# A change to a kernel

A Trainium2 kernel in raw Bass. Each change is traced through the code before it is run; then its result is given, and at the end why.

## The inputs

From the reference program:

~~~python
D_MODEL = 1024
BATCH = 1
SEQ = 256
DEPTH = 2
HEAD_DIM = 64
D_MIX = D_MODEL
NSA_HEADS = (D_MIX // 2) // HEAD_DIM
NSA_KV_HEADS = 2
NSA_GROUP = NSA_HEADS // NSA_KV_HEADS
CMP_LEN = 32
CMP_STRIDE = 16
CMP_HIDDEN = 256
SLC_BLOCK = 64
SLC_TOPK = 16
WINDOW = 512
WIN_BLOCK = 128
SEL_QBLOCK = 64
N_BRANCH = 3
CONV_CH = D_MIX // 4
CONV_K = 31
RET_HEADS = (D_MIX // 4) // HEAD_DIM
RET_CHUNK = 128
ROPE_BASE = 10000.0
D_FF = ((8 * D_MODEL // 3 + 255) // 256) * 256
N_EXPERTS = 8
TOP_K = 2
MOE_BLOCK = 256
NSA_Q_W = NSA_HEADS * HEAD_DIM
NSA_KV_W = NSA_KV_HEADS * HEAD_DIM
NSA_GATE_W = NSA_HEADS * N_BRANCH
RET_W = RET_HEADS * HEAD_DIM
IN_SPLITS = (NSA_Q_W, NSA_KV_W, NSA_KV_W, NSA_KV_W, NSA_KV_W, NSA_KV_W, NSA_KV_W, NSA_GATE_W, 2 * CONV_CH, RET_W, RET_W, RET_W, RET_W)
D_IN = NSA_Q_W + 6 * NSA_KV_W + NSA_GATE_W + 2 * CONV_CH + 4 * RET_W
NEG_INF = -1e30
FORCE_SCORE = 1e9
EPS = 1e-6
kernel_name = 'hybrid_nsa_conformer_retention_moe'
def setup_inputs(seed: int = 0) -> dict:
    key = jax.random.key(seed)
    ks = jax.random.split(key, 20)
    L = DEPTH
    ND = (DEPTH + 1) // 2
    NM = DEPTH // 2
    nrm = lambda k, shape, s: jax.random.normal(k, shape, jnp.float32) * s
    return {
        'x': nrm(ks[0], (BATCH, SEQ, D_MODEL), 1.0),
        'ln_attn': 1.0 + nrm(ks[1], (L, D_MODEL), 0.1),
        'w_in': nrm(ks[2], (L, D_MODEL, D_IN), D_MODEL ** -0.5),
        'cmp_pe': nrm(ks[3], (L, 2, CMP_LEN, HEAD_DIM), 0.1),
        'cmp_w1': nrm(ks[4], (L, 2, CMP_LEN * HEAD_DIM, CMP_HIDDEN), (CMP_LEN * HEAD_DIM) ** -0.5),
        'cmp_w2': nrm(ks[5], (L, 2, CMP_HIDDEN, HEAD_DIM), CMP_HIDDEN ** -0.5),
        'conv_w': nrm(ks[6], (L, CONV_K, CONV_CH), CONV_K ** -0.5),
        'conv_b': nrm(ks[7], (L, CONV_CH), 0.02),
        'conv_ln_g': 1.0 + nrm(ks[8], (L, CONV_CH), 0.1),
        'conv_ln_b': nrm(ks[9], (L, CONV_CH), 0.02),
        'conv_pw': nrm(ks[10], (L, CONV_CH, CONV_CH), CONV_CH ** -0.5),
        'ret_gn': 1.0 + nrm(ks[11], (L, RET_W), 0.1),
        'w_out': nrm(ks[12], (L, D_MIX, D_MODEL), D_MIX ** -0.5),
        'ln_ffn': 1.0 + nrm(ks[13], (L, D_MODEL), 0.1),
        'ffn_w13': nrm(ks[14], (ND, D_MODEL, 2 * D_FF), D_MODEL ** -0.5),
        'ffn_w2': nrm(ks[15], (ND, D_FF, D_MODEL), D_FF ** -0.5),
        'router': nrm(ks[16], (NM, D_MODEL, N_EXPERTS), D_MODEL ** -0.5),
        'moe_w13': nrm(ks[17], (NM, N_EXPERTS, D_MODEL, 2 * D_FF), D_MODEL ** -0.5),
        'moe_w2': nrm(ks[18], (NM, N_EXPERTS, D_FF, D_MODEL), D_FF ** -0.5),
        'ln_final': 1.0 + nrm(ks[19], (D_MODEL,), 0.1),
    }
def setup_inputs(seed=0):
    import zlib
    import numpy as np
    out = dict(_drawn_inputs(seed))
    spreads = {}
    factors = {'conv_ln_b': 3.084}
    for name, (base, spread) in spreads.items():
        noise = np.random.default_rng([zlib.crc32(name.encode()), seed]).standard_normal(out[name].shape)
        drawn = base * np.exp(spread * noise) if base else spread * noise
        out[name] = __import__('jax').numpy.asarray(drawn.astype(out[name].dtype))
    for name, factor in factors.items():
        out[name] = (out[name] * factor).astype(out[name].dtype)
    return out
~~~

## The kernel

This version passes the check below. Parts that the changes do not touch are left out, as marked.

~~~python
from contextlib import ExitStack
import numpy as np
import concourse.bass as bass
from concourse import mybir
F32 = mybir.dt.float32
F32R = mybir.dt.float32r
I32 = mybir.dt.int32
ALU = mybir.AluOpType
ACT = mybir.ActivationFunctionType
AX = mybir.AxisListType
P = 128
D = 1024
T = 256
NT = T // P
KD = D // P
DEPTH = 2
HD = 64
HEADS = 8
HPG = 4
CMP_STRIDE, CMP_LEN, CMP_HID = 16, 32, 256
NBLK = T // CMP_STRIDE - CMP_LEN // CMP_STRIDE + 1
CB = 16
CONV_CH, CONV_K = 256, 31
NC = CONV_CH // P
RET_HEADS = 4
D_FF = 2816
FC = 256
STEPS = D_FF // FC
EXPERTS = 8
SCALE = HD ** -0.5
NEG = -1e30
EPS, LN_EPS = 1e-6, 1e-5
ARENA = 22330
SLOTS = 3
SLOT = 6144
FFN_ITEM = KD * 2 * FC + (FC // P) * D
MIX_ITEMS = (KD * 768, KD * 768, KD * 536, KD * 768, 16 * CMP_HID + 2 * P, 16 * CMP_HID + 2 * HD + 2 * CONV_CH,
             KD * 512, KD * 512)
MIX_OFF = [sum(MIX_ITEMS[:n]) * P for n in range(len(MIX_ITEMS) + 1)]
MIX_FILLS = [len([m for m in range(len(MIX_ITEMS)) if m % SLOTS == s]) for s in range(SLOTS)]
FFN_FILLS = [len([m for m in range(STEPS) if m % SLOTS == s]) for s in range(SLOTS)]
CONSTS = {}
CONST_COLS = 0
# ... lines 44 to 48 left out
PARAMS = {}
PARAM_COLS = 0
# ... lines 51 to 54 left out
UNITS = [(br, g, i, c, n) for br in range(2) for g in range(2) for i, c, n in ((0, 0, 4), (1, 0, 2), (1, 2, 2))]
CONV_PARTS = 8
MIXER = (
# ... lines 58 to 67 left out
PSUM_GROUPS = {"norm": 4, "q": 1, "ks": 1, "score": 1, "kcv": 1, "cg": 1, "ca": 1, "probT": 1, "vsw": 1, "pv": 1,
# ... lines 69 to 71 left out
BANKS = 8
LAST_READ = (("ks", 0, 0), ("ca", 0, 0), ("rqk", 1, 0), ("rvg", 1, 0), ("cmpkv", 0, 0), ("conv_pw", 0, 0),
             ("out", 0, 1), ("out", 1, 1))
LAST_STEP = [max(j for j in range(STEPS) if j % SLOTS == s) for s in range(SLOTS)]
LAST_ITEM = [max(m for m in range(len(MIX_ITEMS)) if m % SLOTS == s) for s in range(SLOTS)]
GROUP = {}
# ... lines 78 to 83 left out
def spread(ap, axis, n):
    u = ap.unsqueeze(axis)
    shape = list(u.shape)
    shape[axis] = n
    return u.broadcast_to(shape)
def hybrid_trunk_kernel(nc, x_in, consts_in, params_in, mix_in, ffn_in, moe_in, router_in, final_in, out):
    with ExitStack() as ctx:
        def sb(name, shape, dt=F32):
            return ctx.enter_context(nc.sbuf_tensor(name, shape, dt))
        def sem(name):
            return ctx.enter_context(nc.semaphore(name))
        ps = ctx.enter_context(nc.psum_tensor("ps", [P, BANKS, 512], F32))
# ... lines 96 to 105 left out
        def arena_of():
            at = [0]
            def view(name, shape):
                n = int(np.prod(shape[1:]))
                v = arena[:, at[0]:at[0] + n]
                at[0] += n
                assert at[0] <= ARENA, (name, at[0])
                dims = " ".join(f"a{i}" for i in range(1, len(shape)))
                return v.rearrange(f"p ({dims}) -> p {dims}", **{f"a{i}": shape[i] for i in range(1, len(shape))})
            return view
# ... lines 116 to 159 left out
        gT = ffn("gT", [P, 3, FC // P, P])
        logit = ffn("logit", [P, NT, EXPERTS])
        rcmp = ffn("rcmp", [P, 3, NT, EXPERTS, EXPERTS])
        rwork = ffn("rwork", [P, 4, NT, EXPERTS])
        rmax = ffn("rmax", [P, 2, NT])
        sel = ffn("sel", [P, NT, EXPERTS + 1])
        gate = ffn("gate", [P, NT, EXPERTS + 1])
        rank = ffn("rank", [P, NT, EXPERTS + 1])
        cnt = ffn("cnt", [P, EXPERTS])
        cmx = ffn("cmx", [P, 1])
        over = sb("over", [P, 1], I32)
        pick = ffn("pick", [P, NT, P])
        spill = ffn("spill", [P, NT, P])
        spillT = ffn("spillT", [P, T])
        xeT = ffn("xeT", [P, KD, P])
        ye = ffn("ye", [P, 2, 512])
        res = xn
        bank_full = [sem(f"bank_full{b}") for b in range(BANKS)]
        bank_free = [sem(f"bank_free{b}") for b in range(BANKS)]
        slot_full = [sem(f"slot_full{s}") for s in range(SLOTS)]
        s_in = sem("s_in")
        s_x = sem("s_x")
        s_zero = sem("s_zero")
        s_ss = sem("s_ss")
        s_ms = sem("s_ms")
        s_root = sem("s_root")
        s_xn = sem("s_xn")
        s_amax = sem("s_amax")
        s_exp = sem("s_exp")
        s_cs2 = sem("s_cs2")
        s_cexp = sem("s_cexp")
        s_cprob = sem("s_cprob")
        s_conv = sem("s_conv")
        s_cvar = sem("s_cvar")
        s_croot = sem("s_croot")
        s_cln = sem("s_cln")
        s_rvar = sem("s_rvar")
        s_rroot = sem("s_rroot")
        s_ret = sem("s_ret")
        s_osum = sem("s_osum")
        v_done = sem("v_done")
        a_done = sem("a_done")
        s_up = sem("s_up")
        s_silu = sem("s_silu")
        s_gated = sem("s_gated")
        s_gtp = sem("s_gtp")
        s_gT = sem("s_gT")
        s_down = sem("s_down")
        s_dense = sem("s_dense")
        s_logit = sem("s_logit")
        s_lcopy = sem("s_lcopy")
        s_m1 = sem("s_m1")
        s_rexp = sem("s_rexp")
        s_sel = sem("s_sel")
        s_rankp = sem("s_rankp")
        s_over = sem("s_over")
        s_pick = sem("s_pick")
        s_spill = sem("s_spill")
        s_gather = sem("s_gather")
        s_xeT = sem("s_xeT")
        s_spt = sem("s_spt")
        s_sptc = sem("s_sptc")
        s_ye = sem("s_ye")
        s_scat = sem("s_scat")
        s_xadd = sem("s_xadd")
        s_res = sem("s_res")
        s_out = sem("s_out")
        def const(name, n=None):
            a, w = CONSTS[name]
            return cst[:, a:a + (n or w)]
        def param(l, name):
            a, w = PARAMS[name]
            return par[:, l, a:a + w]
        ident = const("ident")
        INPUTS = 5
        def bank(l, stage, k=0, j=0):
            return ps[:, GROUP[(l, stage, k, j)][0], :]
        def full(eng, l, stage, k=0, j=0):
            b, n = GROUP[(l, stage, k, j)]
            eng.wait_ge(bank_full[b], n)
        def freed(eng, l, stage, k=0, j=0):
            b, n = GROUP[(l, stage, k, j)]
            eng.wait_ge(bank_free[b], n)
        def is_full(ins, l, stage, k=0, j=0):
            ins.then_inc(bank_full[GROUP[(l, stage, k, j)][0]], 1)
        def is_free(ins, l, stage, k=0, j=0):
            ins.then_inc(bank_free[GROUP[(l, stage, k, j)][0]], 1)
        def mix_fill(l, m):
            s = m % SLOTS
            return l * (MIX_FILLS[s] + FFN_FILLS[s]) + m // SLOTS + 1
        def ffn_base(l, s):
            return l * (MIX_FILLS[s] + FFN_FILLS[s]) + MIX_FILLS[s]
        def item(m):
            return ring[:, m % SLOTS, 0:MIX_ITEMS[m]]
        block = ctx.enter_context(nc.Block())
        @block.sync
        def _(sp):
            sp.dma_start(x[:], x_in.rearrange("(i p) d -> p i d", p=P)).then_inc(s_x, 16)
            sp.dma_start(cst[:], consts_in).then_inc(s_in, 16)
            sp.dma_start(par[:], params_in).then_inc(s_in, 16)
            def ffn_items(l, u0, tiles, src):
                for j in range(STEPS):
                    s = j % SLOTS
                    if j >= SLOTS:
                        sp.wait_ge(s_down, u0 + tiles * (j - SLOTS + 1))
                    else:
                        full(sp, l, *LAST_READ[LAST_ITEM[s]])
                        if l:
                            sp.wait_ge(s_down, u0 - STEPS + LAST_STEP[s] + 1)
                    sp.dma_start(ring[:, s, :], src(j)).then_inc(slot_full[s], 16)
            for l in range(DEPTH):
                for m, n in enumerate(MIX_ITEMS):
                    s = m % SLOTS
                    if m >= SLOTS:
                        full(sp, l, *LAST_READ[m - SLOTS])
                    elif l:
                        sp.wait_ge(s_down, NT * (LAST_STEP[s] + 1))
                    src = mix_in[l, MIX_OFF[m]:MIX_OFF[m + 1]].rearrange("(p n) -> p n", p=P)
                    sp.dma_start(item(m), src).then_inc(slot_full[s], 16)
                    if l == 0 and m == 1:
                        sp.dma_start(router[:], router_in).then_inc(s_in, 16)
                        sp.dma_start(gfin[:], final_in).then_inc(s_in, 16)
                if l == 0:
                    ffn_items(0, 0, NT, lambda j: ffn_in[j])
                else:
                    with sp.Fori(0, EXPERTS) as e:
                        ffn_items(1, NT * STEPS + e * STEPS, 1, lambda j: moe_in[e * STEPS + j])
            sp.wait_ge(s_over, 1)
            more = sp.value_load(over[0:1, 0:1], min_val=0, max_val=1)
            with sp.If(more > 0):
                with sp.Fori(0, EXPERTS) as e:
                    ffn_items(1, NT * STEPS + (EXPERTS + e) * STEPS, 1, lambda j: moe_in[e * STEPS + j])
            for i in range(NT):
                sp.wait_ge(s_res, i + 1)
                sp.dma_start(out[i * P:(i + 1) * P, :], res[:, i, :]).then_inc(s_out, 16)
            sp.wait_ge(s_out, NT * 16)
        @block.tensor
        def _(pe):
            def mm(o, lhsT, rhs, first, last):
                return nc.tensor.matmul(o, lhsT, rhs, start=first, stop=last, skip_group_check=True)
            def flip(o, a):
                return nc.tensor.transpose(o, a, ident)
            def begin(l, stage, k=0, j=0):
                b, n = GROUP[(l, stage, k, j)]
                if n > 1:
                    pe.wait_ge(bank_free[b], n - 1)
                return ps[:, b, :]
            def landed(l, m):
                pe.wait_ge(slot_full[m % SLOTS], 16 * mix_fill(l, m))
            def width_major(o, m, width, col):
                w = item(m).rearrange("p (k n) -> p k n", k=KD)
                for k in range(KD):
                    last = mm(o, w[:, k, col:col + P], hT[:, k, :], k == 0, k == KD - 1)
                return last
            def token_major(o, m, i, col, n):
                w = item(m).rearrange("p (k n) -> p k n", k=KD)
                for k in range(KD):
                    last = mm(o, hT[:, k, i * P:(i + 1) * P], w[:, k, col:col + n], k == 0, k == KD - 1)
                return last
# ... lines 319 to 533 left out
            def up(b, i, s, lhsT, half):
                w = ring[:, s, 0:KD * 2 * FC].rearrange("p (k n) -> p k n", k=KD)
                for k in range(4 * half, 4 * half + 4):
                    last = mm(ps[:, b, :], lhsT[:, k, i * P:(i + 1) * P], w[:, k, :], k == 0, k == KD - 1)
                if half:
                    last.then_inc(s_up, 1)
            def turn(b, u):
                pe.wait_ge(s_gated, u + 1)
                if not isinstance(u, int) or u > 0:
                    pe.wait_ge(s_gT, u)
                for c in range(FC // P):
                    last = flip(ps[:, 3, c * P:(c + 1) * P], gated[:, b, c * P:(c + 1) * P])
                last.then_inc(s_gtp, 1)
            def down(b, u, s, y0, first, final):
                pe.wait_ge(s_gT, u + 1)
                w = ring[:, s, KD * 2 * FC:].rearrange("p (c n) -> p c n", c=FC // P)
                for c in range(FC // P):
                    for n in range(2):
                        last = mm(ps[:, y0 + n, :], gT[:, b, c, :], w[:, c, n * 512:(n + 1) * 512],
                                  first and c == 0, final and c == FC // P - 1)
                last.then_inc(s_down, 1)
            def steps(tiles, lhsT, u0, base, before_sums=None):
                def unit(j, g, i):
                    v = j * tiles + i
                    u = u0 + v + g * (SLOTS * tiles)
                    if i == 0:
                        pe.wait_ge(slot_full[j % SLOTS], 16 * (base[j % SLOTS] + (j // SLOTS + 1) + g))
                    if not isinstance(u, int) or u > 1:
                        pe.wait_ge(s_gated, u - 1)
                    up(v % 3, i, j % SLOTS, lhsT, 0)
                    if v:
                        turn((v - 1) % 3, u - 1)
                    up(v % 3, i, j % SLOTS, lhsT, 1)
                    if v == 1 and before_sums is not None:
                        before_sums()
                    if v:
                        jp, ip = divmod(v - 1, tiles)
                        down((v - 1) % 3, u - 1, jp % SLOTS, 4 + 2 * ip, jp == 0, False)
                for j in range(2):
                    for i in range(tiles):
                        unit(j, 0, i)
                with pe.Fori(0, (STEPS - 2) // SLOTS) as g:
                    for j in range(2, 2 + SLOTS):
                        for i in range(tiles):
                            unit(j, g, i)
            def last_down(tiles, u0):
                v = tiles * STEPS - 1
                turn(v % 3, u0 + v)
                down(v % 3, u0 + v, (STEPS - 1) % SLOTS, 4 + 2 * (tiles - 1), False, True)
            def dense():
                for q in range(4):
                    freed(pe, 0, "norm", 1, q)
                steps(NT, hT, 0, [ffn_base(0, s) for s in range(SLOTS)])
                last_down(NT, 0)
            def gather(n):
                pe.wait_ge(s_pick, n + 1)
                for half in range(2):
                    for q in range(4):
                        c = 4 * half + q
                        for i in range(NT):
                            last = mm(ps[:, 6 + half, q * P:(q + 1) * P], xn[:, i, c * P:(c + 1) * P],
                                      pick[:, i, :], i == 0, i == NT - 1)
                    last.then_inc(s_gather, 1)
            def experts(rnd):
                n0 = rnd * (EXPERTS + 1)
                if rnd:
                    pe.wait_ge(s_xadd, 4 * EXPERTS)
                gather(n0)
                with pe.Fori(0, EXPERTS) as e:
                    ex = e + rnd * EXPERTS
                    ue = NT * STEPS + ex * STEPS
                    pe.wait_ge(s_xeT, 2 * (n0 + e) + 2)
                    steps(1, xeT, ue, [ffn_base(1, s) + FFN_FILLS[s] * ex for s in range(SLOTS)],
                          lambda: pe.wait_ge(s_ye, 2 * ex))
                    pe.wait_ge(s_xadd, 4 * ex)
                    gather(n0 + e + 1)
                    last_down(1, ue)
                    pe.wait_ge(s_spill, ex + 1)
                    pe.wait_ge(s_gT, ue + STEPS)
                    for i in range(NT):
                        last = flip(ps[:, 3, i * P:(i + 1) * P], spill[:, i, :])
                    last.then_inc(s_spt, 1)
                    pe.wait_ge(s_sptc, ex + 1)
                    pe.wait_ge(s_xeT, 2 * (n0 + e) + 4)
                    for i in range(NT):
                        for n in range(2):
                            if i == 0:
                                pe.wait_ge(s_ye, 2 * ex + (n + 1))
                            else:
                                pe.wait_ge(s_xadd, 4 * ex + (n + 1))
                            mm(ps[:, 6 + n, :], spillT[:, i * P:(i + 1) * P], ye[:, n, :], True, True)\
                                .then_inc(s_scat, 1)
            pe.wait_ge(s_in, INPUTS * 16 - 16)
            mixer(0)
            dense()
            mixer(1)
            for q in range(4):
                freed(pe, 1, "norm", 1, q)
            for i in range(NT):
                for k in range(KD):
                    last = mm(ps[:, 0, i * EXPERTS:(i + 1) * EXPERTS], hT[:, k, i * P:(i + 1) * P], router[:, k, :],
                              k == 0, k == KD - 1)
            last.then_inc(s_logit, 1)
            pe.wait_ge(s_sel, 1)
            n = EXPERTS + 1
            mm(ps[:, 1, 0:n], const("before"), sel[:, 0, :], True, True)
            mm(ps[:, 1, n:2 * n], const("before"), sel[:, 1, :], True, False)
            mm(ps[:, 1, n:2 * n], const("ones"), sel[:, 0, :], False, True)
            mm(ps[:, 1, 2 * n:3 * n], const("ones"), sel[:, 0, :], True, False)
            mm(ps[:, 1, 2 * n:3 * n], const("ones"), sel[:, 1, :], False, True).then_inc(s_rankp, 1)
            pe.wait_ge(s_over, 1)
            experts(0)
            more = pe.value_load(over[0:1, 0:1], min_val=0, max_val=1)
            with pe.If(more > 0):
                experts(1)
        @block.scalar
        def _(act):
            A = nc.scalar.activation
            def rms_squares(n):
                for i in range(NT):
                    A(xn[:, i, :], x[:, i, :], ACT.Square, accum_out=stat[:, 0, i:i + 1]).then_inc(s_ss, 1)
                act.wait_ge(s_ms, n + 1)
                A(stat[:, 2, :], stat[:, 1, :], ACT.Sqrt).then_inc(s_root, 1)
            def mixer(l):
                for stage, k in MIXER:
                    if stage == "norm":
                        if k == 0 and l == 0:
                            act.wait_ge(s_x, 16)
                        elif k == 0:
                            act.wait_ge(s_dense, 4)
                        else:
                            for q in range(4):
                                freed(act, l, "out", q // 2, q % 2)
                        rms_squares(2 * l + k)
                    elif stage == "q":
                        full(act, l, stage, k)
                        is_free(A(qT[:, 2 * k:2 * k + 2, :], bank(l, stage, k).rearrange("p (c t) -> p c t", c=2),
                                  ACT.Copy), l, stage, k)
                    elif stage == "cg":
                        full(act, l, stage)
                        is_free(A(sig[:], bank(l, stage).rearrange("p (c t) -> p c t", c=NC), ACT.Sigmoid), l, stage)
                    elif stage == "vsw":
                        full(act, l, stage)
                        is_free(A(vv[:].rearrange("p i b g d -> p (i b g d)"), bank(l, stage), ACT.Copy), l, stage)
                    elif stage == "rvg":
                        full(act, l, stage, k)
                        o = bank(l, stage, k)
                        A(rv[:, k, :, :].rearrange("p h d -> p (h d)"), o[:, 0:256], ACT.Copy)
                        is_free(A(rgate[:, k, :, :].rearrange("p h d -> p (h d)"), o[:, 256:512], ACT.Silu),
                                l, stage, k)
                    elif stage == "gl":
                        full(act, l, stage)
                        is_free(A(gates[:].rearrange("p i h b -> p (i h b)"), bank(l, stage)[:, 0:NT * 24],
                                  ACT.Sigmoid), l, stage)
                    elif stage == "score":
                        br, g, i, c0, n = UNITS[k]
                        keys = (i + 1) * P
                        act.wait_ge(s_amax, l * len(UNITS) + k + 1)
# ... lines 692 to 728 left out
                    elif stage == "convT":
                        act.wait_ge(s_cvar, l + 1)
                        A(clst[:, 3, :], clst[:, 2, :], ACT.Sqrt).then_inc(s_croot, 1)
                    elif stage == "retnorm":
                        act.wait_ge(s_rvar, l + 1)
                        A(rst[:, 3, :, :], rst[:, 2, :, :], ACT.Sqrt).then_inc(s_rroot, 1)
                    elif stage == "convB":
                        full(act, l, stage)
                        g, b = param(l, "conv_g"), param(l, "conv_beta")
                        for c in range(NC):
                            last = A(cact[:, c, :], bank(l, stage)[:, c * T:(c + 1) * T], ACT.Silu,
                                     bias=b[:, c:c + 1], scale=g[:, c:c + 1])
                        is_free(last, l, stage)
                    elif stage == "attn_sum":
                        full(act, l, stage, k)
                        is_free(A(catT[:, 0:4, k * P:(k + 1) * P],
                                  bank(l, stage, k).rearrange("p (q t) -> p q t", q=4), ACT.Copy), l, stage, k)
                    elif stage in ("conv_pw", "retcat"):
                        full(act, l, stage)
                        m = 4 if stage == "conv_pw" else 6
                        is_free(A(catT[:, m:m + 2, :], bank(l, stage).rearrange("p (q t) -> p q t", q=2), ACT.Copy),
                                l, stage)
            def turned(b, u):
                if not isinstance(u, int) or u > 1:
                    act.wait_ge(s_down, u - 1)
                act.wait_ge(s_gtp, u + 1)
                A(gT[:, b, :, :], ps[:, 3, 0:FC].rearrange("p (c t) -> p c t", c=FC // P), ACT.Copy)\
                    .then_inc(s_gT, 1)
            def steps(tiles, u0):
                def unit(j, g, i):
                    v = j * tiles + i
                    u = u0 + v + g * (SLOTS * tiles)
                    if v:
                        turned((v - 1) % 3, u - 1)
                    if not isinstance(u, int) or u > 1:
                        act.wait_ge(s_gated, u - 1)
                    act.wait_ge(s_up, u + 1)
                    A(silu[:, v % 3, :], ps[:, v % 3, 0:FC], ACT.Silu).then_inc(s_silu, 1)
                for j in range(2):
                    for i in range(tiles):
                        unit(j, 0, i)
                with act.Fori(0, (STEPS - 2) // SLOTS) as g:
                    for j in range(2, 2 + SLOTS):
                        for i in range(tiles):
                            unit(j, g, i)
            def dense():
                steps(NT, 0)
                turned((NT * STEPS - 1) % 3, NT * STEPS - 1)
            def experts(rnd):
                n0 = rnd * (EXPERTS + 1)
                def picked(n):
                    for half in range(2):
                        act.wait_ge(s_gather, 2 * n + (half + 1))
                        for q in range(4):
                            c = 4 * half + q
                            last = A(xeT[:, c, :], ps[:, 6 + half, q * P:(q + 1) * P], ACT.Copy,
                                     scale=param(1, "ln_ffn")[:, c:c + 1])
                        last.then_inc(s_xeT, 1)
                picked(n0)
                with act.Fori(0, EXPERTS) as e:
                    ex = e + rnd * EXPERTS
                    ue = NT * STEPS + ex * STEPS
                    steps(1, ue)
                    picked(n0 + e + 1)
                    turned((STEPS - 1) % 3, ue + STEPS - 1)
                    act.wait_ge(s_spt, ex + 1)
                    A(spillT[:], ps[:, 3, 0:T], ACT.Copy).then_inc(s_sptc, 1)
                    act.wait_ge(s_down, ue + STEPS)
                    if rnd:
                        act.wait_ge(s_scat, 4 * EXPERTS)
                    act.wait_ge(s_scat, 4 * ex)
                    A(ye[:, 0, :], ps[:, 4, :], ACT.Copy).then_inc(s_ye, 1)
                    A(ye[:, 1, :], ps[:, 5, :], ACT.Copy).then_inc(s_ye, 1)
            act.wait_ge(s_in, INPUTS * 16 - 16)
            mixer(0)
            dense()
            mixer(1)
            act.wait_ge(s_m1, 2)
            A(rwork[:, 1, :, :], rwork[:, 0, :, :], ACT.Exp).then_inc(s_rexp, 1)
            act.wait_ge(s_over, 1)
            experts(0)
            more = act.value_load(over[0:1, 0:1], min_val=0, max_val=1)
            with act.If(more > 0):
                experts(1)
            act.wait_ge(s_xadd, 4 * EXPERTS)
            rms_squares(2 * DEPTH)
        @block.vector
        def _(dve):
            V = nc.vector
            made = [0]
            def link(ins):
                made[0] += 1
                ins.then_inc(v_done, 1)
                dve.wait_ge(v_done, made[0])
            def rms_apply(n, gain=None):
                dve.wait_ge(s_ss, NT * (n + 1))
                V.tensor_scalar(stat[:, 1, :], stat[:, 0, :], 1.0 / D, EPS, ALU.mult, ALU.add).then_inc(s_ms, 1)
                dve.wait_ge(s_root, n + 1)
                link(V.reciprocal(stat[:, 3, :], stat[:, 2, :]))
                if gain is None:
                    for i in range(NT):
                        V.tensor_scalar(xn[:, i, :], x[:, i, :], stat[:, 3, i:i + 1], None, ALU.mult)\
                            .then_inc(s_xn, 1)
                else:
                    for i in range(NT):
                        V.scalar_tensor_tensor(out=res[:, i, :], in0=x[:, i, :], scalar=stat[:, 3, i:i + 1],
                                               in1=gain, op0=ALU.mult, op1=ALU.mult).then_inc(s_res, 1)
            def conv_part(l, part):
                w = param(l, "conv_w").rearrange("p (c k) -> p c k", c=NC)
                b = param(l, "conv_b")
                taps = range(part * CONV_K // CONV_PARTS, (part + 1) * CONV_K // CONV_PARTS)
                for k in taps:
                    for c in range(NC):
                        win = hc[:, c, k:k + T]
                        o = cacc[:, (CONV_K - 1 - k) % 2, c, :]
                        if k == 0:
                            ins = V.tensor_scalar(o, win, w[:, c, 0:1], b[:, c:c + 1], ALU.mult, ALU.add)
                        else:
                            ins = V.scalar_tensor_tensor(out=o, in0=win, scalar=w[:, c, k:k + 1],
                                                         in1=cacc[:, (CONV_K - k) % 2, c, :], op0=ALU.mult,
                                                         op1=ALU.add)
                    if k == CONV_K - 1:
                        ins.then_inc(s_conv, 1)
                    else:
                        link(ins)
            def mixer(l):
                for stage, k in MIXER:
                    if stage == "norm":
                        rms_apply(2 * l + k)
                        gain = param(l, "ln_attn" if k == 0 else "ln_ffn")
                        for q in range(4):
                            i, half = divmod(q, 2)
                            full(dve, l, stage, k, q)
                            is_free(V.tensor_tensor(hT[:, 4 * half:4 * half + 4, i * P:(i + 1) * P],
                                                    bank(l, stage, k, q).rearrange("p (c t) -> p c t", c=4),
                                                    spread(gain[:, 4 * half:4 * half + 4], 2, P), ALU.mult),
                                    l, stage, k, q)
                    elif stage == "ks":
                        full(dve, l, stage)
                        is_free(V.tensor_copy(kT[:], bank(l, stage).rearrange("p (c t) -> p c t", c=2)), l, stage)
                    elif stage == "kcv":
                        full(dve, l, stage)
                        src = bank(l, stage).rearrange("p (v c j r) -> p v j c r", v=2, c=CB, j=8, r=2)
                        pe_ = param(l, "pe").rearrange("p (v h j) -> p v h j", v=2, h=2)
                        for g in range(2):
                            for r in range(2):
                                for hi in range(2):
                                    lo = r * HD
                                    for v in range(2):
                                        last = V.tensor_tensor(
# ... lines 879 to 1019 left out
            def steps(tiles, u0):
                def unit(j, g, i):
                    v = j * tiles + i
                    u = u0 + v + g * (SLOTS * tiles)
                    if not isinstance(u, int) or u > 1:
                        dve.wait_ge(s_gtp, u - 1)
                    dve.wait_ge(s_silu, u + 1)
                    V.tensor_tensor(gated[:, v % 3, :], ps[:, v % 3, FC:2 * FC], silu[:, v % 3, :], ALU.mult)\
                        .then_inc(s_gated, 1)
                for j in range(2):
                    for i in range(tiles):
                        unit(j, 0, i)
                with dve.Fori(0, (STEPS - 2) // SLOTS) as g:
                    for j in range(2, 2 + SLOTS):
                        for i in range(tiles):
                            unit(j, g, i)
            def dense():
                steps(NT, 0)
                dve.wait_ge(s_down, NT * STEPS)
                for i in range(NT):
                    for n in range(2):
                        xs = x[:, i, n * 512:(n + 1) * 512]
                        V.tensor_tensor(xs, ps[:, 4 + 2 * i + n, :], xs, ALU.add).then_inc(s_dense, 1)
            def routing():
                dve.wait_ge(s_logit, 1)
                lg = logit
                V.memset(sel[:], 0.0)
                V.memset(gate[:], 0.0)
                link(V.tensor_copy(lg[:], ps[:, 0, 0:NT * EXPERTS].rearrange("p (i e) -> p i e", i=NT)))
                tie = const("earlier").rearrange("p (e f) -> p e f", e=EXPERTS)
                for i in range(NT):
                    mine, other = spread(lg[:, i, :], 2, EXPERTS), spread(lg[:, i, :], 1, EXPERTS)
                    V.tensor_tensor(rcmp[:, 0, i, :, :], other, mine, ALU.is_gt)
                    link(V.tensor_tensor(rcmp[:, 1, i, :, :], other, mine, ALU.is_equal))
                    link(V.tensor_tensor(rcmp[:, 2, i, :, :], rcmp[:, 1, i, :, :], tie, ALU.mult))
                    link(V.tensor_tensor(rcmp[:, 0, i, :, :], rcmp[:, 0, i, :, :], rcmp[:, 2, i, :, :], ALU.add))
                link(V.tensor_reduce(rwork[:, 3, :, :], rcmp[:, 0, :, :, :], AX.X, ALU.add))
                link(V.tensor_reduce(rmax[:, 0, :], lg[:], AX.X, ALU.max))
                V.tensor_scalar(sel[:, :, 0:EXPERTS], rwork[:, 3, :, :], 1.5, None, ALU.is_lt).then_inc(s_sel, 1)
                for i in range(NT):
                    V.tensor_scalar(rwork[:, 0, i, :], lg[:, i, :], rmax[:, 0, i:i + 1], None, ALU.subtract)\
                        .then_inc(s_m1, 1)
                dve.wait_ge(s_sel, 1)
                dve.wait_ge(s_rexp, 1)
                link(V.tensor_tensor(rwork[:, 2, :, :], rwork[:, 1, :, :], sel[:, :, 0:EXPERTS], ALU.mult))
                link(V.tensor_reduce(rmax[:, 1, :], rwork[:, 2, :, :], AX.X, ALU.add))
                link(V.reciprocal(rmax[:, 0, :], rmax[:, 1, :]))
                link(V.tensor_tensor(gate[:, :, 0:EXPERTS], rwork[:, 2, :, :], spread(rmax[:, 0, :], 2, EXPERTS),
                                     ALU.mult))
                dve.wait_ge(s_rankp, 1)
                n = EXPERTS + 1
                V.tensor_copy(rank[:], ps[:, 1, 0:2 * n].rearrange("p (i e) -> p i e", i=NT))
                link(V.tensor_reduce(cmx[:], ps[:, 1, 2 * n:2 * n + EXPERTS], AX.X, ALU.max))
                V.tensor_scalar(over[:], cmx[:], P + 0.5, None, ALU.is_gt).then_inc(s_over, 1)
                dve.wait_ge(s_over, 1)
            def experts(rnd):
                n0 = rnd * (EXPERTS + 1)
                slots = const("slot").rearrange("p (r s) -> p r s", r=NT)[:, rnd, :]
                def picks(dst, by, e, done):
                    for i in range(NT):
                        last = V.tensor_scalar(dst[:, i, :], slots, rank[:, i, bass.ds(e, 1)], by[:, i, bass.ds(e, 1)],
                                               ALU.is_equal, ALU.mult)
                    last.then_inc(done, 1)
                if rnd:
                    dve.wait_ge(s_gather, 2 * n0)
                picks(pick, sel, 0, s_pick)
                with dve.Fori(0, EXPERTS) as e:
                    ex = e + rnd * EXPERTS
                    dve.wait_ge(s_gather, 2 * (n0 + e) + 2)
                    picks(pick, sel, e + 1, s_pick)
                    dve.wait_ge(s_spt, ex)
                    picks(spill, gate, e, s_spill)
                    steps(1, NT * STEPS + ex * STEPS)
                    for i in range(NT):
                        for n in range(2):
                            dve.wait_ge(s_scat, 4 * ex + (2 * i + n + 1))
                            xs = x[:, i, n * 512:(n + 1) * 512]
                            V.tensor_tensor(xs, ps[:, 6 + n, :], xs, ALU.add).then_inc(s_xadd, 1)
            V.memset(hc[:], 0.0)
            link(V.memset(blocks[:], 0.0))
            dve.wait_ge(s_in, INPUTS * 16 - 16)
            mixer(0)
            dense()
            mixer(1)
            routing()
            experts(0)
            more = dve.value_load(over[0:1, 0:1], min_val=0, max_val=1)
            with dve.If(more > 0):
                experts(1)
            rms_apply(2 * DEPTH, gain=gfin[:])
        @block.gpsimd
        def _(pool):
            pass
def _constants():
    c = np.zeros((P, CONST_COLS), np.float32)
    def put(name, v):
        a, n = CONSTS[name]
        c[:, a:a + n] = np.asarray(v, np.float32).reshape(P, n)
    p = np.arange(P)
    put("ident", np.eye(P))
    put("causal", np.where(p[None, :] <= p[:, None], 0.0, NEG))
    tok = p[:, None, None] + P * np.arange(NT)[None, :, None]
    blk = np.arange(CB)[None, None, :]
    seen = (blk * CMP_STRIDE + CMP_LEN - 1 <= tok) & (blk < NBLK)
    put("cmp_add", np.where(seen, 0.0, NEG))
    put("cmp_keep", seen)
    put("head_block", p[:, None] // CB == np.arange(HEADS)[None, :])
    half = HD // 2
    inv = np.float32(10000.0) ** (-np.arange(half, dtype=np.float32) / np.float32(half))
    ang = (tok.astype(np.float32) * inv[None, None, :]).astype(np.float32)
    put("cos", np.concatenate([np.cos(ang), np.cos(ang)], -1))
    put("sin", np.concatenate([-np.sin(ang), np.sin(ang)], -1))
    lg = np.log1p(-np.exp2(-5.0 - np.arange(RET_HEADS)))
    rel = np.arange(T)[None, None, :] - p[:, None, None]
    put("decay", np.where(rel >= 0, np.exp(np.maximum(rel, 0) * lg[None, :, None]) * SCALE, 0.0))
    put("before", p[:, None] < p[None, :])
    put("ones", np.ones((P, P)))
    put("slot", np.broadcast_to(np.arange(NT * P)[None, :], (P, NT * P)))
    e = np.arange(EXPERTS)
    put("earlier", np.broadcast_to((e[None, :] < e[:, None])[None], (P, EXPERTS, EXPERTS)))
    return c
def _by_partition(w, k):
    return w.reshape(k, P, -1).transpose(1, 0, 2)
def _layout(a):
    f = {n: np.asarray(v) for n, v in a.items()}
    q = [np.r_[c * HD:(c + 1) * HD, (4 + c) * HD:(5 + c) * HD] for c in range(HPG)]
    at = lambda s, n: np.arange(s, s + n)
    kc, vc, ks, vs, kw, vw = (at(512 + n * 128, 128) for n in range(6))
    gl, conv = at(1280, 24), at(1304, 512)
    rq, rk, rv, rg = (at(1816 + n * 256, 256) for n in range(4))
    cols = [np.concatenate(q + [ks, kw]), np.concatenate([kc, vc, conv]), np.concatenate([vs, vw, gl, rk]),
            np.concatenate([rq, rv, rg])]
    mix, params = [], []
    for l in range(DEPTH):
        parts = [_by_partition(f["w_in"][l][:, c], KD) for c in cols]
        w1 = [_by_partition(f["cmp_w1"][l, v], 16) for v in range(2)]
        w2 = [_by_partition(f["cmp_w2"][l, v], 2) for v in range(2)]
        pw = _by_partition(f["conv_pw"][l], NC)
        flat = lambda *z: np.concatenate([y.reshape(P, -1) for y in z], axis=1)
        parts.append(flat(w1[0], np.concatenate([w2[0], w2[0]], axis=2)))
        parts.append(flat(w1[1], w2[1], pw))
        wo = _by_partition(f["w_out"][l], KD)
        parts += [wo[:, :, :512], wo[:, :, 512:]]
        mix.append(np.concatenate([np.ascontiguousarray(z).reshape(-1) for z in parts]))
        wide = lambda v: v.reshape(-1, P).T
        pe = f["cmp_pe"][l].reshape(2, 16, P).transpose(2, 0, 1).reshape(P, 32)
        cw = f["conv_w"][l].T.reshape(NC, P, CONV_K).transpose(1, 0, 2).reshape(P, -1)
        params.append(np.concatenate([
            wide(f["ln_attn"][l]), wide(f["ln_ffn"][l]), pe, cw, wide(f["conv_b"][l]), wide(f["conv_ln_g"][l]),
            wide(f["conv_ln_b"][l]), np.broadcast_to(f["ret_gn"][l][None], (P, RET_HEADS * HD))], axis=1))
    def ffn(w13, w2):
        n = w13.shape[0]
        up = w13.reshape(n, KD, P, 2, STEPS, FC).transpose(0, 4, 2, 1, 3, 5).reshape(n, STEPS, P, -1)
        down = w2.reshape(n, STEPS, FC // P, P, D).transpose(0, 1, 3, 2, 4).reshape(n, STEPS, P, -1)
        return np.concatenate([up, down], axis=3).reshape(n * STEPS, P, FFN_ITEM)
# ... lines 1175 to 1180 left out
_ORDER = ["x_in", "consts_in", "params_in", "mix_in", "ffn_in", "moe_in", "router_in", "final_in"]
def kernel(**inputs):
    import concourse.bacc as _bacc
    from concourse.bass_utils import run_bass_kernel_spmd as _run
    nc = _bacc.Bacc("TRN2", target_bir_lowering=False, num_devices=1)
    arrays = _layout(inputs)
    args = [nc.dram_tensor(n, arrays[n].shape, F32, kind="ExternalInput").ap() for n in _ORDER]
    args.append(nc.dram_tensor("out_0", (T, D), F32, kind="ExternalOutput").ap())
    hybrid_trunk_kernel(nc, *args)
    r = _run(nc, [arrays], core_ids=[0])
    return r.results[0]["out_0"].reshape(1, T, D)
~~~

## The check

Each version is built for the chip and then run in the instruction-level simulator with its race detector on. The run must end, and the outputs must be finite and agree with the reference within bounds. A version can fail by a data race, a semaphore race, a deadlock, NaN or inf, wrong values, a read of memory that it has not written, or a refusal by the build. The simulator fills memory that was never written with NaN and refuses most reads of bytes that still belong to an earlier tile.

## Change 1, to the kernel above

~~~diff
--- before.py
+++ after.py
@@ -222,6 +222,7 @@
         s_ye = sem("s_ye")
         s_scat = sem("s_scat")
         s_xadd = sem("s_xadd")
+        s_last = sem("s_last")
         s_res = sem("s_res")
         s_out = sem("s_out")
         def const(name, n=None):
@@ -231,7 +232,7 @@
             a, w = PARAMS[name]
             return par[:, l, a:a + w]
         ident = const("ident")
-        INPUTS = 5
+        INPUTS = 4
         def bank(l, stage, k=0, j=0):
             return ps[:, GROUP[(l, stage, k, j)][0], :]
         def full(eng, l, stage, k=0, j=0):
@@ -597,15 +598,15 @@
             def experts(rnd):
                 n0 = rnd * (EXPERTS + 1)
                 if rnd:
-                    pe.wait_ge(s_xadd, 4 * EXPERTS)
+                    pe.wait_ge(s_xadd, 4 * EXPERTS + 1)
                 gather(n0)
                 with pe.Fori(0, EXPERTS) as e:
                     ex = e + rnd * EXPERTS
                     ue = NT * STEPS + ex * STEPS
                     pe.wait_ge(s_xeT, 2 * (n0 + e) + 2)
                     steps(1, xeT, ue, [ffn_base(1, s) + FFN_FILLS[s] * ex for s in range(SLOTS)],
-                          lambda: pe.wait_ge(s_ye, 2 * ex))
-                    pe.wait_ge(s_xadd, 4 * ex)
+                          lambda: pe.wait_ge(s_ye, 2 * ex + 1))
+                    pe.wait_ge(s_xadd, 4 * ex + 1)
                     gather(n0 + e + 1)
                     last_down(1, ue)
                     pe.wait_ge(s_spill, ex + 1)
@@ -618,12 +619,14 @@
                     for i in range(NT):
                         for n in range(2):
                             if i == 0:
-                                pe.wait_ge(s_ye, 2 * ex + (n + 1))
+                                pe.wait_ge(s_ye, 2 * ex + (n + 2))
                             else:
-                                pe.wait_ge(s_xadd, 4 * ex + (n + 1))
+                                pe.wait_ge(s_xadd, 4 * ex + (n + 2))
                             mm(ps[:, 6 + n, :], spillT[:, i * P:(i + 1) * P], ye[:, n, :], True, True)\
                                 .then_inc(s_scat, 1)
-            pe.wait_ge(s_in, INPUTS * 16 - 16)
+            for s in (s_scat, s_spt):
+                pe.nop().then_inc(s, 1)
+            pe.wait_ge(s_in, INPUTS * 16)
             mixer(0)
             dense()
             mixer(1)
@@ -791,15 +794,14 @@
                     steps(1, ue)
                     picked(n0 + e + 1)
                     turned((STEPS - 1) % 3, ue + STEPS - 1)
-                    act.wait_ge(s_spt, ex + 1)
+                    act.wait_ge(s_spt, ex + 2)
                     A(spillT[:], ps[:, 3, 0:T], ACT.Copy).then_inc(s_sptc, 1)
                     act.wait_ge(s_down, ue + STEPS)
-                    if rnd:
-                        act.wait_ge(s_scat, 4 * EXPERTS)
-                    act.wait_ge(s_scat, 4 * ex)
+                    act.wait_ge(s_scat, 4 * ex + 1)
                     A(ye[:, 0, :], ps[:, 4, :], ACT.Copy).then_inc(s_ye, 1)
                     A(ye[:, 1, :], ps[:, 5, :], ACT.Copy).then_inc(s_ye, 1)
-            act.wait_ge(s_in, INPUTS * 16 - 16)
+            act.nop().then_inc(s_ye, 1)
+            act.wait_ge(s_in, INPUTS * 16)
             mixer(0)
             dense()
             mixer(1)
@@ -810,7 +812,7 @@
             more = act.value_load(over[0:1, 0:1], min_val=0, max_val=1)
             with act.If(more > 0):
                 experts(1)
-            act.wait_ge(s_xadd, 4 * EXPERTS)
+            act.wait_ge(s_last, 1)
             rms_squares(2 * DEPTH)
         @block.vector
         def _(dve):
@@ -1087,17 +1089,18 @@
                     ex = e + rnd * EXPERTS
                     dve.wait_ge(s_gather, 2 * (n0 + e) + 2)
                     picks(pick, sel, e + 1, s_pick)
-                    dve.wait_ge(s_spt, ex)
+                    dve.wait_ge(s_spt, ex + 1)
                     picks(spill, gate, e, s_spill)
                     steps(1, NT * STEPS + ex * STEPS)
                     for i in range(NT):
                         for n in range(2):
-                            dve.wait_ge(s_scat, 4 * ex + (2 * i + n + 1))
+                            dve.wait_ge(s_scat, 4 * ex + (2 * i + n + 2))
                             xs = x[:, i, n * 512:(n + 1) * 512]
                             V.tensor_tensor(xs, ps[:, 6 + n, :], xs, ALU.add).then_inc(s_xadd, 1)
+            dve.nop().then_inc(s_xadd, 1)
             V.memset(hc[:], 0.0)
             link(V.memset(blocks[:], 0.0))
-            dve.wait_ge(s_in, INPUTS * 16 - 16)
+            dve.wait_ge(s_in, INPUTS * 16)
             mixer(0)
             dense()
             mixer(1)
@@ -1106,6 +1109,7 @@
             more = dve.value_load(over[0:1, 0:1], min_val=0, max_val=1)
             with dve.If(more > 0):
                 experts(1)
+            dve.nop().then_inc(s_last, 1)
             rms_apply(2 * DEPTH, gain=gfin[:])
         @block.gpsimd
         def _(pool):
~~~

### Trace

1. Hunks in order.
 - H1 adds semaphore `s_last`.
 - H2 sets `INPUTS` from 5 to 4.
 - H3 (tensor) raises the `s_xadd` and `s_ye` thresholds in `experts` by one.
 - H4 raises the scatter waits by one, adds two `pe.nop()` increments (`s_scat`, `s_spt`) and changes the `s_in` wait.
 - H5 (scalar) raises the `s_spt` and `s_scat` waits, drops `if rnd: act.wait_ge(s_scat, 4 * EXPERTS)`, adds a nop on `s_ye` and changes the `s_in` wait.
 - H6 replaces `act.wait_ge(s_xadd, 4 * EXPERTS)` by `act.wait_ge(s_last, 1)` before the last `rms_squares`, which reads `x`.
 - H7 (vector) raises the `s_spt` and `s_scat` waits, adds a nop on `s_xadd` and changes the `s_in` wait.
 - H8 adds `dve.nop().then_inc(s_last, 1)` after the `If`.
 No tile, bank, shape or index moves.

2. H2. The old threshold is 5*16-16 = 64 and the new one is 4*16 = 64. The sync engine raises `s_in` by 16 for each of `cst`, `par`, `router` and `gfin`, which is 64. All three engines use the new form, so nothing changes.

3. `s_xadd`. Increments: one from the nop, then four per expert.
 - ex=0: the tensor engine waits `4*0+1 = 1` before `gather(1)`, met by the nop. The second-row waits are 2 and 3: nop plus one add, nop plus two adds. The old values were 1 and 2.
 - ex=3: wait 13 = 1 + 12, then 14 and 15.
 - ex=7: wait 29, then 30 and 31. The final count is 33.
 - Round one: `4*EXPERTS+1 = 33`, all of round zero.
 Could the nop's unit stand in for a real add? It is counted in every threshold on this semaphore, and the only threshold left at the old value was the scalar one that H6 removes. The counts hold.

4. `s_ye`. One from the scalar nop, then two per expert.
 - ex=0: `before_sums` waits 1. That precedes the first down matmul into banks 4 and 5, when no expert copy is outstanding. The scatter waits are 2 and 3, that is, copies of halves 0 and 1.
 - ex=4: `before_sums` waits 9 = 1 + 8; scatters wait 10 and 11.
 - ex=7: 15, then 16 and 17; the total is 17.
 Each matmul still sees the half of `ye` it reads.

5. `s_scat`. One from the tensor nop, then four per expert.
 - The scalar engine at ex=0 waits 1 before writing `ye`; at ex=3 it waits 13; at ex=7 it waits 29. Each is exactly the preceding experts' matmuls, so `ye` is not overwritten under a read.
 - The vector engine at ex=0 waits 2, 3, 4, 5 for (i,n) = (0,0) to (1,1), one matmul each; at ex=7 it waits 30 to 33.
 - The dropped `if rnd` wait asked for 32. In round one ex starts at 8, so the following wait asks for 33, which includes all 32 real increments and the nop. The removed wait was implied.

6. `s_spt`. One from the nop, then one per expert. The scalar engine waits ex+2: 2 at ex=0, 9 at ex=7, which is the flips of that expert. The vector engine waits ex+1 before rewriting `spill`: 1 at ex=0, and 8 at ex=7, meaning flips of experts 0 to 6. Neither loses an edge.

7. Could an early wait be met by two different increments, a semaphore race? Take the scalar wait for `s_scat >= 1` at ex=0. The first scatter matmul needs `s_ye >= 2`, so it needs the scalar copy that comes after this wait. Only the nop can meet it. For tensor `s_xadd >= 1`, the first add needs `s_scat >= 2`, whose matmul is issued after that wait. For vector `s_spt >= 1`, the flips come after `pe.wait_ge(s_spill, 1)`, which needs the picks after the wait. For tensor `s_ye >= 1`, the copy needs `s_down` at `ue + STEPS`, whose last matmul is later. No ambiguity appears.

8. Do the four opening nops need completed work behind them? They stand at the head of their engines' streams and guard no earlier instruction. `dve.nop()` precedes both memsets, so its early firing publishes nothing. These nops only shift counts.

9. H6 and H8: who orders the last residual adds before the final squares? Writer, vector at ex=7:
 `V.tensor_tensor(xs, ps[:, 6 + n, :], xs, ALU.add).then_inc(s_xadd, 1)`.
 The last one covers `x[:, 1, 512:1024]`. Reader, scalar: `A(xn[:, i, :], x[:, i, :], ACT.Square, ...)`. Previously the scalar wait for `s_xadd >= 32` used increments attached to the adds, the 32nd being the last add of round zero. Now the edge is `dve.nop().then_inc(s_last, 1)`.

10. Does that nop fire only after the adds complete? The Trainium skill's PSUM page says a nop is a sequencer instruction. The sequencer waits only for earlier instructions to be dispatched, so an increment on a trailing nop is not a completion signal. Between the last add and the nop the vector stream has only the loop exit, `dve.value_load(over...)` and the `If`. There is no `dve.wait_ge(s_xadd, 33)` and no drain in the printed lines. The nop can raise `s_last` to 1 while the 512-column add is still in flight.

11. Does anything else order the two? The scalar engine's last waits before `s_last` are `s_down`, `s_scat >= 29` and its own `value_load`. `s_scat >= 29` covers matmuls of experts 0 to 6. The expert 7 scatters require `s_ye` from the scalar engine itself, so they and the four adds come after the last scalar wait of round zero. All four adds to `x` rest on `s_last` alone. The vector engine's next wait, `s_ss` in `rms_apply`, comes after the squares and is no help. Could `value_load` drain the vector pipe? It reads `over`, ordered long ago by `s_over`, and the Trainium skill does not state a drain. The Vector page adds that pipeline emptying between vector operations is not a visibility fence, and the code's own `link` waits even for a same-engine dependency.

12. Does round one matter? `over` selects it at run time. If skipped, the nop follows round zero's adds; if taken, it follows round one's. The unguarded edge exists in both cases. A deadlock is excluded: `s_last` gets one unconditional increment before `rms_apply`.

13. Weighing. The shifted counts all agree, `INPUTS` is neutral, and the removed `if rnd` wait was redundant. The fault met first is the read of `x` by the final `rms_squares` against the last vector adds, released by a nop that does not signal completion. A race detector should report this pair. The residual doubt is whether the simulator treats the vector nop as ordered behind earlier vector work. The forecast is a data race on `x`.

Verdict before the run: it fails with a data race (chance of passing: 24 in 100).

### Result

The version failed with a data race.

~~~text
RaceCondition: Single-core race (core 0)
READ(x) without proper synchronization with prior op WRITE(x) which is DVE instruction #624, but this READ is only synchronized with DVE instructions through #623.
Prior Instruction I-4166 : DVE TensorTensor wait:S[s_scat]>=R[DVE_tmp_4163] out=[dt.float32@x_set+1024:[[2048, 128], [1, 512]]] in=[dt.float32@ps_set+3072:[[4096, 128], [1, 512]], dt.float32@x_set+1024:[[2048, 128], [1, 512]]] op=AluOpType.add  update:S[s_xadd]++1
Current Instruction I-3138 : ACT Activation out=[dt.float32@xn_set+1024:[[2048, 128], [1, 1024]], dt.float32@stat_set+1:[[8, 128], [1, 1]]] in=[dt.float32@x_set+1024:[[2048, 128], [1, 1024]], 0, 1, 0] func=ActivationFunctionType.Square  update:S[s_ss]++1
~~~

## Trying a fix

Step 10 found this. The message's WRITE, I-4166 at `x_set+1024`, is the third add, `x[:, 1, 0:512]`; the READ, I-3138, is the square of `x[:, 1, :]`. `s_last` must publish completed adds in whichever round ran, so each `experts(rnd)` must end with a counted `s_xadd` wait.

~~~diff
--- before.py
+++ after.py
@@ -1098,4 +1098,5 @@
                             xs = x[:, i, n * 512:(n + 1) * 512]
                             V.tensor_tensor(xs, ps[:, 6 + n, :], xs, ALU.add).then_inc(s_xadd, 1)
+                dve.wait_ge(s_xadd, 4 * EXPERTS * (rnd + 1) + 1)
             dve.nop().then_inc(s_xadd, 1)
             V.memset(hc[:], 0.0)
~~~

The vector engine now waits for 33 after round zero and 65 after round one: the opening nop plus every add. Both totals are reached by its own earlier instructions, so no deadlock arises, and round-one increments follow the first wait. The trailing nop then follows completed adds. The remaining risk is that the detector does not carry that knowledge through a nop, or that the first fault hid another at the end. Chance of passing: 90 in 100.

The patched version passed the check.

The run confirms that the printed race is gone and nothing else is reported; the patched version was not run on a chip, and the run does not show whether round one was taken. The wait cures the fault and keeps `s_last`. It gives up the vector engine running on past its last adds, after round zero even where round one follows. "must end with" is too strong: the scalar engine could instead wait on `s_xadd` itself, for 33 after its `experts(0)` and for 65 after its `experts(1)` inside the `If`, and `s_last` would not be needed.

## Why change 1 failed

The deciding rule is on the Trainium skill's PSUM page: a nop waits only for earlier instructions to be dispatched, so its increment does not signal their completion. In the kernel before change 1, ACT waited for the 32 round-zero adds directly, through increments attached to those adds. By that page a chip could also read stale `x` (not run).

The trace in hindsight. The forecast was right. Step 10 decided it, by applying the nop rule to `s_last`; step 9 had named the lost edge.

Step 11 is false where it says "All four adds to `x` rest on `s_last` alone". The scalar engine learns of all four only through `s_last`, but the completion of two of them before the nop is ordered by other waits. In expert 7 the tensor engine waits `s_xadd` 30 and 31, the first two adds, before its second-row scatters; DVE then waits `s_scat` 32 and 33 for those. Adds (0,0) and (0,1) are therefore complete before the nop, and (1,0) and (1,1) are exposed. This fits a message that calls #623 synchronized.

The recounted thresholds in steps 3 to 6 hold. The result settles step 13's doubt: the simulator does not take the nop as completion of earlier vector work. No deciding step rested on left-out lines.

To carry over. When a wait on increments attached to compute instructions is replaced by a wait on a nop's increment, check that their completion is ordered before the nop: its engine waits first for those instructions' own semaphore, or for one that is raised only after they complete. An increment on a drain instruction, or on the last of the instructions where they complete in order, is another way. Count separately which writes are already covered by a round trip through another engine.
